# A change to a kernel

A Trainium2 kernel in Tile for eight cores. Each change is traced through the code before it is run; then its result is given, and at the end why.

## The inputs

From the reference program:

~~~python
D_MODEL = 1024
BATCH = 1
SEQ = 512
DEPTH = 2
CHUNK = 64
N_META = 16
WINDOW = 128
WINDOW_CHUNKS = WINDOW // CHUNK
HEAD_DIM = 64
ATTN_WIDTH = D_MODEL // 2
N_Q_HEADS = ATTN_WIDTH // HEAD_DIM
N_KV_HEADS = max(1, N_Q_HEADS // 4)
GQA_GROUP = N_Q_HEADS // N_KV_HEADS
KV_WIDTH = N_KV_HEADS * HEAD_DIM
ROPE_THETA = 10000.0
POOL_WIDTH = D_MODEL - ATTN_WIDTH
POOL_SIZES = (2, 4, 8, 16)
N_POOL_GROUPS = len(POOL_SIZES)
POOL_GROUP = POOL_WIDTH // N_POOL_GROUPS
IN_WIDTH = ATTN_WIDTH + 2 * KV_WIDTH + POOL_WIDTH
MIX_WIDTH = ATTN_WIDTH + POOL_WIDTH
D_FF = ((8 * D_MODEL // 3 + 127) // 128) * 128
CONV_WIDTH = 3
EPS = 1e-6
NEG_INF = -1e30
kernel_name = "hymba_swa_sink_pool_convffn"
_drawn_inputs = setup_float32
def setup_float32(seed: int = 0) -> dict:
    key = jax.random.key(0)
    ks = jax.random.split(key, 17)
    def nrm(k, shape, scale):
        return scale * jax.random.normal(k, shape, jnp.float32)
    return {
        "x": nrm(ks[0], (BATCH, SEQ, D_MODEL), 1.0),
        "meta_tokens": nrm(ks[1], (N_META, D_MODEL), 1.0),
        "attn_norm_g": 1.0 + nrm(ks[2], (DEPTH, D_MODEL), 0.02),
        "w_in": nrm(ks[3], (DEPTH, D_MODEL, IN_WIDTH), D_MODEL ** -0.5),
        "q_norm_g": 1.0 + nrm(ks[4], (DEPTH, HEAD_DIM), 0.02),
        "k_norm_g": 1.0 + nrm(ks[5], (DEPTH, HEAD_DIM), 0.02),
        "sinks": nrm(ks[6], (DEPTH, N_Q_HEADS), 0.5),
        "w_pool": nrm(ks[7], (DEPTH, N_POOL_GROUPS, POOL_GROUP, POOL_GROUP), POOL_GROUP ** -0.5),
        "pool_scale": 1.0 + nrm(ks[8], (DEPTH, POOL_WIDTH), 0.02),
        "w_out": nrm(ks[9], (DEPTH, MIX_WIDTH, D_MODEL), MIX_WIDTH ** -0.5),
        "ffn_norm_g": 1.0 + nrm(ks[10], (DEPTH, D_MODEL), 0.02),
        "w_gate": nrm(ks[11], (DEPTH, D_MODEL, D_FF), D_MODEL ** -0.5),
        "w_up": nrm(ks[12], (DEPTH, D_MODEL, D_FF), D_MODEL ** -0.5),
        "conv_w": nrm(ks[13], (DEPTH, CONV_WIDTH, D_FF), CONV_WIDTH ** -0.5),
        "conv_b": nrm(ks[14], (DEPTH, D_FF), 0.01),
        "w_down": nrm(ks[15], (DEPTH, D_FF, D_MODEL), D_FF ** -0.5),
    }
def setup_float32(seed=0):
    import zlib
    import numpy as np
    out = dict(_drawn_inputs(seed))
    spreads = {}
    factors = {'attn_norm_g': 3.397,
     'q_norm_g': 8.0,
     'k_norm_g': 8.0,
     'sinks': 8.0,
     'pool_scale': 3.806,
     'ffn_norm_g': 2.938,
     'conv_b': 8.0}
    for name, (base, spread) in spreads.items():
        noise = np.random.default_rng([zlib.crc32(name.encode()), seed]).standard_normal(out[name].shape)
        drawn = base * np.exp(spread * noise) if base else spread * noise
        out[name] = __import__('jax').numpy.asarray(drawn.astype(out[name].dtype))
    for name, factor in factors.items():
        out[name] = (out[name] * factor).astype(out[name].dtype)
    return out
def setup_inputs():
    return {k: jnp.asarray(v).astype(jnp.bfloat16) for k, v in setup_float32(0).items()}
~~~

## The kernel

This version passes the check below. Parts that the changes do not touch are left out, as marked.

~~~python
import numpy as np
import ml_dtypes
from concourse import mybir
import concourse.bass as bass
from concourse.replica_groups import PhysicalAddress, get_dma_mask_from_physical, logical_to_physical_core_id
F32 = mybir.dt.float32
BF = mybir.dt.bfloat16
F16 = mybir.dt.float16
ACT = mybir.ActivationFunctionType
ALU = mybir.AluOpType
AX = mybir.AxisListType
G8 = [list(range(8))]
CORES = ("core_a", "core_b", "hbm")
DEPTH, D, T, OWN, META, HID = 2, 1024, 80, 64, 16, 352
EPS = 1e-6
POOLS = (2, 4, 8, 16)
HT = (128, 128, 96)
def input_shard_spec():
    return {
        "x": (None, CORES, None),
        "w_gate": (None, None, CORES),
        "w_up": (None, None, CORES),
        "w_down": (None, CORES, None),
        "conv_w": (None, None, CORES),
        "conv_b": (None, CORES),
    }
# ... lines 27 to 66 left out
def kernel(tc, ins, outs):
# ... lines 68 to 72 left out
    with contextlib.ExitStack() as es:
        cst = es.enter_context(tc.sbuf_pool(name="cst", bufs=1))
        wts = es.enter_context(tc.sbuf_pool(name="wts", bufs=1))
        wk = es.enter_context(tc.sbuf_pool(name="wk", bufs=2))
        wk1 = es.enter_context(tc.sbuf_pool(name="wk1", bufs=1))
        psp = es.enter_context(tc.psum_pool(name="psp", bufs=1))
        def ps(shape, dt=F32, *, bank):
            n = 1
            for s in shape[1:]:
                n *= s
            full = psp.tile([128, 512], F32, name=f"ps{bank}")
            ap = full[:] if dt == F32 else full[:].bitcast(dt)
            ap = ap[0:shape[0], 0:n]
            if len(shape) == 3:
                ap = ap.rearrange("p (a b) -> p a b", b=shape[2])
            elif len(shape) == 4:
                ap = ap.rearrange("p (a b c) -> p a b c", b=shape[2], c=shape[3])
            return ap
        mm = nc.tensor.matmul
        V, S, P = nc.vector, nc.scalar, nc.gpsimd
        ET = mybir.EngineType
        es.enter_context(tc.manual_schedule(engines={ET.PE, ET.Activation, ET.DVE, ET.SP}))
        SYNC = mybir.DependencyInfo(mybir.DependencyClass.Sync, mybir.DependencyReason.DATA)
        def after(dma, gate):
            tc.add_manual_dep(dma.ins, gate.ins.name, SYNC, reason="load order")
        def bc(ap, shape):
            return ap.to_broadcast(shape)
        xt = cst.tile([T, D], BF, name="xt")
        eyeb = cst.tile([128, 128], BF, name="eyeb")
        stg = cst.tile([4, 128], BF, name="stg")
        sks = cst.tile([2, 8], BF, name="sks")
        sta = cst.tile([16, 128], BF, name="sta")
        stb = cst.tile([48, 128], BF, name="stb")
# ... lines 106 to 108 left out
        S.dma_start(out=eyeb[:], in_=eyeb_t[:, :])
        S.dma_start(out=sta[:], in_=ins["attn_norm_g"].rearrange("l (k p) -> (l k) p", p=128))
        S.dma_start(out=stg[2:4, 0:64], in_=ins["k_norm_g"][:, :])
        S.dma_start(out=stg[0:2, 0:64], in_=ins["q_norm_g"][:, :])
        S.dma_start(out=sks[:, 0:8], in_=ins["sinks"][:, :])
        pidP = nc.gpsimd.partition_id()
        W = []
        for l in range(DEPTH):
            W.append(dict(
                win=wts.tile([128, 8, 768], BF, name=f"win{l}"),
                wq=wts.tile([128, 8, 4, 2, 64], BF, name=f"wq{l}"),
                wout=wts.tile([128, 8, D], BF, name=f"wout{l}"),
                wpool=wts.tile([128, 4, 128], BF, name=f"wpool{l}"),
                wg=wts.tile([128, 8, 384], BF, name=f"wg{l}"),
                wu=wts.tile([128, 8, HID], BF, name=f"wu{l}"),
                wd=wts.tile([128, 3, D], BF, name=f"wd{l}"),
            ))
        rope = cst.tile([128, 2, T], F32, name="rope")
        amat = cst.tile([T, 4, T], BF, name="amat")
        ahal = cst.tile([16, 4, T], BF, name="ahal")
        mrow = cst.tile([1, 145], BF, name="mrow")
        perm = cst.tile([128, 128], F32, name="perm")
        blk = cst.tile([128, 128], BF, name="blk")
        sel = cst.tile([8, 5, 128], BF, name="sel")
        def ld_kv(l, ks):
            src = ins["w_in"][l].rearrange("(k p) c -> p k c", p=128)
            return nc.sync.dma_start(out=W[l]["win"][:, ks, 0:256], in_=src[:, ks, 512:768])
        def ld_u(l, ks):
            src = ins["w_in"][l].rearrange("(k p) c -> p k c", p=128)
            return nc.sync.dma_start(out=W[l]["win"][:, ks, 256:768], in_=src[:, ks, 768:1280])
        QT = []
        def ld_q(l, ks):
            src = ins["w_in"][l].rearrange("(k p) c -> p k c", p=128)
            i = len(QT)
            qt = wk1.tile([128, 4, 512], BF, name=f"qt{i}", tag=("xall0", "xall1", "ys0", "ys1")[i])
            QT.append(qt)
            return nc.sync.dma_start(out=qt[:], in_=src[:, ks, 0:512])
        def cp_q(l, half, eng):
            ks = slice(4 * half, 4 * half + 4)
            for a in range(2):
                dst = W[l]["wq"][:, ks, :, a, :]
                src = QT[2 * l + half][:, :, 256 * a:256 * a + 256].rearrange("p k (s d) -> p k s d", d=64)
                if eng is S or eng is None and a == 1:
                    S.activation(dst, src, ACT.Copy)
                else:
                    V.tensor_copy(dst, src)
        def ld_wpool(l):
            return nc.sync.dma_start(out=W[l]["wpool"][:], in_=ins["w_pool"][l].rearrange("g c d -> c g d"))
        def ld_wout_hi(l, kk=(4, 6)):
            wo = ins["w_out"][l]
            return [nc.sync.dma_start(out=W[l]["wout"][:, k:k + 2, :], in_=wo[128 * k:128 * k + 256, :].rearrange("(k p) c -> p k c", p=128))
                    for k in kk]
        def ld_wout_lo(l, aa=(0, 1)):
            wo = ins["w_out"][l]
            return [nc.sync.dma_start(out=W[l]["wout"][64 * a:64 * a + 64, 0:4, :],
                                      in_=wo[256 * a:256 * a + 256, :].rearrange("(s d) c -> d s c", d=64)) for a in aa]
        def ld_gu(l):
            return [nc.sync.dma_start(out=W[l][n][:, :, 0:HID], in_=ins[s][l].rearrange("(k p) c -> p k c", p=128))
                    for n, s in (("wg", "w_gate"), ("wu", "w_up"))]
        def ld_d(l):
            return [nc.sync.dma_start(out=W[l]["wd"][:, 0:2, :], in_=ins["w_down"][l, 0:256, :].rearrange("(k p) c -> p k c", p=128)),
                    nc.sync.dma_start(out=W[l]["wd"][0:96, 2, :], in_=ins["w_down"][l, 256:352, :])]
# ... lines 171 to 176 left out
        ld_q(0, K1)
        P.dma_start(out=rope[:], in_=rope_t[bass.ds(pidP, 1)].rearrange("o p a t -> (o p) a t"))
        P.dma_start(out=perm[:], in_=perm_t[:, :])
        P.dma_start(out=blk[:], in_=blk_t[:, :])
        P.dma_start(out=mrow[:], in_=mask_t[bass.ds(pidP, 1)].rearrange("o p t -> (o p) t"))
        P.dma_start(out=sel[:], in_=sel_t[:, :, :])
        P.dma_start(out=amat[:], in_=a_t[bass.ds(pidP, 1)].rearrange("o p a t -> (o p) a t"))
        P.dma_start(out=ahal[:], in_=ah_t[bass.ds(pidP, 1)].rearrange("o p a t -> (o p) a t"))
        P.dma_start(out=stb[16:24, :], in_=ins["pool_scale"].rearrange("l (k p) -> (l k) p", p=128))
        P.dma_start(out=stb[0:16, :], in_=ins["ffn_norm_g"].rearrange("l (k p) -> (l k) p", p=128))
# ... lines 187 to 190 left out
        ones = cst.tile([128, 128], BF, name="ones")
        V.memset(ones[:], 1.0)
        onesd = cst.tile([128, 128], BF, name="onesd")
        V.memset(onesd[:], 1.0 / 128)
        pmx = cst.tile([128, T + 1], BF, name="pmx")
        V.memset(pmx[:], 0.0)
        gat = cst.tile([128, 3, 18], BF, name="gat")
        gat2 = cst.tile([128, 530], BF, name="gat2")
        V.memset(gat[:, :, 0:2], 0.0)
        wz = cst.tile([128, 512], BF, name="wz")
        V.memset(wz[:], 0.0)
        pidV = nc.vector.partition_id()
        kall = cst.tile([128, 9, 64], F16, name="kall")
        vall = cst.tile([64, 9, 128], BF, name="vall")
        uall = cst.tile([16, 9, 512], BF, name="uall")
        V.memset(kall[:, 0, :], 0.0)
        V.memset(vall[:, 0, :], 0.0)
        V.memset(uall[:, 0, :], 0.0)
        def spin(n, bank):
            wp = ps([128, 512], bank=bank)
            for i in range(n):
                mm(wp, lhsT=wz[:, 0:128], rhs=wz[:], start=(i == 0), stop=(i == n - 1))
        spin(5, 0)
        h = wk.tile([128, 8, T], F32, name="h")
        xps = []
        for half in range(2):
            xp = ps([128, 4, T], BF, bank=1 + half)
            for k in range(4):
                kk = half * 4 + k
                nc.tensor.transpose(xp[:, k, :], xt[:, kk * 128:kk * 128 + 128], eyeb[0:T, 0:T])
            xps.append(xp)
        sap = ps([128, 16], BF, bank=3)
        nc.tensor.transpose(sap, sta[:], eyeb[0:16, 0:16])
        spin(3, 4)
        vec = cst.tile([128, 16], F32, name="vec")
        vgs = cst.tile([128, 6], F32, name="vgs")
        V.tensor_copy(vec[:], sap)
        V.tensor_copy(stg[:, 64:128], stg[:, 0:64])
        V.tensor_copy(h[:, 0:4, :], xps[0])
        S.activation(h[:, 4:8, :], xps[1], ACT.Copy)
        qg = cst.tile([128, 2], F32, name="qg")
        snt = cst.tile([8, 2], BF, name="snt")
        vecb = cst.tile([128, 48], F32, name="vecb")
        def late_stg0():
            stp = ps([128, 6], BF, bank=6)
            nc.tensor.transpose(stp[:, 0:4], stg[:], eyeb[0:4, 0:4])
            nc.tensor.transpose(stp[0:8, 4:6], sks[:], eyeb[0:2, 0:2])
            return stp
        def late_stg1(stp):
            V.tensor_copy(vgs[:, 0:4], stp[:, 0:4])
            V.tensor_copy(snt[:], stp[0:8, 4:6])
            V.tensor_scalar(qg[:], vgs[:, 0:2], 0.125, None, op0=ALU.mult)
        def late_vecb():
            sbp = ps([128, 48], BF, bank=2)
            nc.tensor.transpose(sbp, stb[:], eyeb[0:48, 0:48])
            V.tensor_copy(vecb[:], sbp)
        def rms_tiles():
            return wk1.tile([128, 8, T], F16, name="hn"), wk1.tile([128, 8, T], BF, name="sq")
        hn, sq = rms_tiles()
        hg = wk1.tile([128, 8, T], F32, name="hg")
        r1 = wk1.tile([128, T], F32, name="r1")
        S.activation(sq[:, 0:4, :], h[:, 0:4, :], ACT.Square)
        S.activation(sq[:, 4:8, :], h[:, 4:8, :], ACT.Square)
        ms1 = ps([128, T], bank=1)
        for k in range(8):
            mm(ms1, lhsT=ones[:], rhs=sq[:, k, :], start=(k == 0), stop=(k == 7))
        stp = late_stg0()
        spin(5, 4)
        for ks in (K0, K1):
            hii = V.tensor_tensor(hg[:, ks, :], h[:, ks, :], bc(vec[:, ks].unsqueeze(2), [128, 4, T]), ALU.mult)
        S.activation(r1[:], ms1, ACT.Ln, bias=EPS, scale=1.0 / D)
        S.activation(r1[:], r1[:], ACT.Exp, scale=-0.5)
        cp_q(0, 0, V)
        for ks in (K0, K1):
            V.tensor_tensor(hn[:, ks, :], hg[:, ks, :], bc(r1[:].unsqueeze(1), [128, 4, T]), ALU.mult)
        cp_q(0, 1, None)
        late_stg1(stp)
        d = ld_u(0, K0)
        after(d, hii)
        ld_u(0, K1)
        def sinks_and_mask(l):
            sc = [ps([128, 2, 145], bank=6), ps([128, 307], bank=7)]
            sm = sc[1][:, 290:307]
            sc[1] = sc[1][:, 0:290].rearrange("p (a b) -> p a b", b=145)
            for a in range(2):
                for pr in range(2):
                    mm(sc[a][:, pr, 80:145], lhsT=ones[0:1, :], rhs=mrow[:, 80:145], start=(pr == 0), stop=False, skip_group_check=True)
                    mm(sc[a][:, pr, 144:145], lhsT=sel[:, 2 * a + pr, :], rhs=snt[:, l:l + 1], start=False, stop=True, skip_group_check=True)
            mm(sm[:, 16:17], lhsT=sel[:, 4, :], rhs=snt[:, l:l + 1], start=False, stop=True, skip_group_check=True)
            return sc, sm
        for l in range(DEPTH):
            w = W[l]
            last = l == DEPTH - 1
            kp = ps([128, T], bank=0)
            qp = [ps([128, 2, T], bank=2 + i) for i in range(2)]
            def kmm(k):
                mm(kp, lhsT=w["win"][:, k, 0:128], rhs=hn[:, k, :], start=(k == 0), stop=(k == 7))
            def qmm(k, ss=range(4)):
                for s in ss:
                    mm(qp[s // 2][:, s % 2, :], lhsT=w["wq"][:, k, s].rearrange("p a d -> p (a d)"), rhs=hn[:, k, :],
                       start=(k == 0 and s % 2 == 0), stop=(k == 7), skip_group_check=True)
            vp = ps([T, 128], bank=4)
            up = ps([T, 512], bank=5)
            def vmm(k):
                mm(vp, lhsT=hn[:, k, :], rhs=w["win"][:, k, 128:256], start=(k == 0), stop=(k == 7))
            def umm(c):
                for k in range(8):
                    mm(up[:, 256 * c:256 * c + 256], lhsT=hn[:, k, :], rhs=w["win"][:, k, 256 + 256 * c:512 + 256 * c],
                       start=(k == 0 and c == 0), stop=(k == 7), skip_group_check=True)
            ks_ = wk1.tile([128, T], F32, name="ks")
            sqk = wk1.tile([128, T], BF, name="sqk")
            fk = wk1.tile([128, T], F32, name="fk")
            rok = ps([128, T + 1], bank=5)
            mst = rok[0:T, T:T + 1]
            rok = rok[:, 0:T]
            msk = ps([128, T], bank=1)
            for k in range(4):
                kmm(k)
            if last:
                for k in range(4):
                    qmm(k)
            for k in range(4, 8):
                kmm(k)
            S.activation(ks_[:], kp, ACT.Copy, scale=vgs[:, 2 + l:3 + l])
            S.activation(sqk[:], kp, ACT.Square)
            if last:
                ms = ps([128, T], bank=6)
                et = wk1.tile([128, T], BF, name="et")
                rt = wk1.tile([T, 1], F32, name="rt")
                for k in range(8):
                    mm(ms, lhsT=ones[:], rhs=sq[:, k, :], start=(k == 0), stop=(k == 7))
                V.scalar_tensor_tensor(et[:], ms, EPS * D, cr[:], op0=ALU.add, op1=ALU.mult)
                for c in range(2):
                    for k in range(4, 8):
                        qmm(k, (2 * c, 2 * c + 1))
            else:
                for k in range(4):
                    qmm(k)
                for k in range(8):
                    vmm(k)
            mm(rok, lhsT=perm[:], rhs=ks_[:], start=True, stop=True)
            mm(msk, lhsT=blk[:], rhs=sqk[:], start=True, stop=not last)
            if last:
                mm(msk, lhsT=onesd[:], rhs=et[:], start=False, stop=True)
            else:
                sc, sm = sinks_and_mask(0)
                for c in range(2):
                    for k in range(4, 8):
                        qmm(k, (2 * c, 2 * c + 1))
            ebias = 0.0 if last else EPS
            if not last:
                S.activation(fk[:], msk, ACT.Ln, bias=ebias)
                S.activation(fk[:], fk[:], ACT.Exp, scale=-0.5)
            t1k = wk1.tile([128, T], F32, name="t1k")
            t2k = wk1.tile([128, T], F32, name="t2k")
            kf = wk1.tile([128, 144], F16, name="kf")
            def kfin():
                V.tensor_tensor(t2k[:], rok, rope[:, 1, :], ALU.mult)
                V.tensor_tensor(t1k[:], t1k[:], t2k[:], ALU.add)
                return V.tensor_tensor(kf[:, 0:80], t1k[:], fk[:], ALU.mult)
            V.tensor_tensor(t1k[:], ks_[:], rope[:, 0, :], ALU.mult)
            if l == 0:
                kfi = kfin()
            qs = wk1.tile([128, 4, T], F32, name="qs")
            sqq = wk1.tile([128, 4, T], BF, name="sqq")
            t1 = wk1.tile([128, 4, T], F32, name="t1")
            t2 = wk1.tile([128, 4, T], F32, name="t2")
            fq = wk1.tile([128, 4, T], F32, name="fq")
            CP = (slice(0, 2), slice(2, 4))
            roq = []
            msq = []
            for c in range(2):
                S.activation(qs[:, CP[c], :], qp[c], ACT.Copy, scale=qg[:, l:l + 1])
                S.activation(sqq[:, CP[c], :], qp[c], ACT.Square)
                V.tensor_tensor(t1[:, CP[c], :], qs[:, CP[c], :], bc(rope[:, 0:1, :], [128, 2, T]), ALU.mult)
                if last and c == 0:
                    V.tensor_tensor(t2k[:], rok, rope[:, 1, :], ALU.mult)
            for c in range(2):
                roq.append(ps([128, 2, T], bank=c))
                mm(roq[c], lhsT=perm[:], rhs=qs[:, CP[c], :], start=True, stop=True)
                V.tensor_tensor(t2[:, CP[c], :], roq[c], bc(rope[:, 1:2, :], [128, 2, T]), ALU.mult)
                if last and c == 0:
                    V.tensor_tensor(t1k[:], t1k[:], t2k[:], ALU.add)
                msq.append(ps([128, 2, T], bank=2 + c))
                mm(msq[c], lhsT=blk[:], rhs=sqq[:, CP[c], :], start=True, stop=not last)
                if last:
                    mm(msq[c], lhsT=onesd[:], rhs=bc(et[:].unsqueeze(1), [128, 2, T]), start=False, stop=True)
            if last:
                S.activation(fk[:], msk, ACT.Ln, bias=ebias)
            S.activation(fq[:, CP[0], :], msq[0], ACT.Ln, bias=ebias)
            if last:
                S.activation(fk[:], fk[:], ACT.Exp, scale=-0.5)
                kfi = V.tensor_tensor(kf[:, 0:80], t1k[:], fk[:], ALU.mult)
            S.activation(fq[:, CP[1], :], msq[1], ACT.Ln, bias=ebias)
            for c in range(2):
                S.activation(fq[:, CP[c], :], fq[:, CP[c], :], ACT.Exp, scale=-0.5)
            if last:
                mm(mst, lhsT=et[0:1, :], rhs=ones[0:1, 0:1], start=True, stop=True)
                S.activation(rt[:], mst, ACT.Ln, scale=1.0 / EPS)
                S.activation(rt[:], rt[:], ACT.Exp, scale=-0.5)
                for k in range(8):
                    vmm(k)
            umm(0)
            if last:
                sc, sm = sinks_and_mask(1)
            us = wk1.tile([T, 512], BF, name="us")
            qf = wk1.tile([128, 4, 64], F16, name="qf")
            qm = wk1.tile([128, 4, META], F16, name="qm")
            vs = wk1.tile([T, 128], BF, name="vs")
            for c in range(2):
                V.tensor_tensor(t1[:, CP[c], :], t1[:, CP[c], :], t2[:, CP[c], :], ALU.add)
            for c in range(2):
                V.tensor_tensor(qf[:, CP[c], :], t1[:, CP[c], 0:64], fq[:, CP[c], 0:64], ALU.mult)
            with tc.collective(replica_groups=G8, shared_outs=[kall[:], vall[:]], sems=2) as cc:
                ik = cc.remote_dma_broadcast_einops(kall[:, 1:9, :], kf[:, 0:64], remote_sem=cc.sems[1], repeat="R p f -> S p R f")
                cc.wait_inc(cc.sems[1], ik, acquire=[kall[:]])
                V.tensor_copy(kf[:, 80:144], kall[:, bass.ds(pidV, 1), :].squeeze(1))
                V.tensor_tensor(qm[:], t1[:, :, 64:80], fq[:, :, 64:80], ALU.mult)
                if last:
                    V.tensor_scalar(vs[:], vp, rt[:], None, op0=ALU.mult)
                else:
                    V.tensor_copy(vs[:], vp)
                iv = cc.remote_dma_broadcast_einops(vall[:, 1:9, :], vs[0:64, :], remote_sem=cc.sems[0], repeat="R p f -> S p R f")
                cc.wait_inc(cc.sems[0], iv, acquire=[vall[:]])
            vpr = wk1.tile([64, 128], BF, name="vpr")
            upr = uall[:, bass.ds(pidT, 1), :].squeeze(1)
            if l == 0:
                late_vecb()
            S.activation(us[:, 0:256], up[:, 0:256], ACT.Copy, scale=rt[:] if last else 1.0)
            negm = wk1.tile([128, 5], F32, name="negm")
            for a in range(2):
                A = slice(64 * a, 64 * a + 64)
                for pr in range(2):
                    mm(sc[a][:, pr, 0:144], lhsT=qf[A, 2 * pr:2 * pr + 2, :].rearrange("p s t -> p (s t)"), rhs=kf[A, :],
                       start=False, stop=True, skip_group_check=True)
            for a in range(2):
                A = slice(64 * a, 64 * a + 64)
                mm(sm[A, 0:16], lhsT=qm[A].rearrange("p s t -> p (s t)"), rhs=kf[A, 64:80], start=False, stop=True, skip_group_check=True)
            umm(1)
            pj = wk1.tile([128, 4, 145], BF, name="pj")
            den = wk1.tile([128, 5], F32, name="den")
            for a in range(2):
                V.tensor_reduce(negm[:, 2 * a:2 * a + 2], sc[a], AX.X, ALU.max, negate=True)
            V.tensor_reduce(negm[:, 4:5], sm, AX.X, ALU.max, negate=True)
            for j in range(4):
                S.activation(pj[:, j, :], sc[j // 2][:, j % 2, :], ACT.Exp, bias=negm[:, j:j + 1], accum_out=den[:, j:j + 1])
            S.activation(pmx[:, 64:81], sm, ACT.Exp, bias=negm[:, 4:5], accum_out=den[:, 4:5])
            usi = S.activation(us[:, 256:512], up[:, 256:512], ACT.Copy, scale=rt[:] if last else 1.0)
            with tc.collective(replica_groups=G8, shared_outs=[uall[:]], sems=1) as cc:
                iu = cc.remote_dma_broadcast_einops(uall[:, 1:9, :], us[48:64, :], remote_sem=cc.sems[0], repeat="R p f -> S p R f")
                cc.wait_inc(cc.sems[0], iu, acquire=[uall[:]])
            if l == 0:
                d = ld_wpool(0)
                after(d, kfi)
                ld_wout_lo(0)
                d = ld_wout_hi(0)
                after(d[0], usi)
                ld_gu(0)
            else:
                d = ld_gu(1)
                after(d[0], usi)
                ld_d(1)
            pp = ps([128, 4, T], bank=5)
            pds = wk1.tile([128, 4, T], BF, name="pds")
            mix = wk1.tile([128, 8, T], BF, name="mix")
            pt = [None, None]
            pt2 = [None, None]
            pts = wk1.tile([T, 5, 128], BF, name="pts")
            pts2 = wk1.tile([64, 4, 128], BF, name="pts2")
            pmn = wk1.tile([128, T], BF, name="pmn")
            OP = ((0, 4), (4, 6), (6, 8))
            def outp(hf, ks):
                a, b = OP[hf]
                for k in ks:
                    for m in range(a, b):
                        mm(ops[hf][:, m - a, :], lhsT=w["wout"][:, k, 128 * m:128 * m + 128], rhs=mix[:, k, :],
                           start=(k == 0 and m == a), stop=(k == 7), skip_group_check=True)
            def pv(a):
                A = slice(64 * a, 64 * a + 64)
                mm(opa[a][A, :, 0:64], lhsT=vs[:, A], rhs=pts[:, 2 * a:2 * a + 2, :], start=True, stop=False)
                mm(opa[a][A, :, 0:64], lhsT=vpr[:, A], rhs=pts2[:, 2 * a:2 * a + 2, :], start=False, stop=True)
            def nrm(j):
                a, i = j // 2, j % 2
                V.tensor_scalar(pj[:, j, 0:144], pj[:, j, 0:144], rcp[:, j:j + 1], None, op0=ALU.mult)
                if i == 0:
                    pt[a] = ps([T, 2 + a, 128], BF, bank=(1, 4)[a])
                    pt2[a] = ps([64, 2, 128], BF, bank=(2, 0)[a])
                nc.tensor.transpose(pt[a][:, i, :], pj[:, j, 0:80], eyeb[:])
                nc.tensor.transpose(pt2[a][:, i, :], pj[:, j, 80:144], eyeb[:])
            def pcopy(a):
                if a == 0:
                    S.activation(pts[:, 0:2, :], pt[a], ACT.Copy)
                else:
                    V.tensor_copy(pts[:, 2:5, :], pt[a])
                S.activation(pts2[:, 2 * a:2 * a + 2, :], pt2[a], ACT.Copy)
            rcp = wk1.tile([128, 5], F32, name="rcp")
            def rec(j):
                V.reciprocal(rcp[:, j:j + 1], den[:, j:j + 1])
            rec(0)
            nrm(0)
            rec(1)
            nrm(1)
            rec(2)
            nrm(2)
            rec(3)
            rec(4)
            nrm(3)
            V.tensor_scalar(pmn[:], pmx[:, 0:T], rcp[:, 4:5], None, op0=ALU.mult)
            nc.tensor.transpose(pt[1][:, 2, :], pmn[:], eyeb[:])
            pcopy(0)
            V.tensor_copy(vpr[:], vall[:, bass.ds(pidV, 1), :].squeeze(1))
            pcopy(1)
            opa = [ps([128, 4, T], bank=6), ps([128, 4, T], bank=7)]
            ops = [ps([128, n, T], bank=q) for n, q in ((4, 1), (2, 2), (2, 4))]
            for g in range(4):
                mm(pp[:, g, :], lhsT=us[:, 128 * g:128 * g + 128], rhs=amat[:, g, :], start=(g == 0), stop=False, skip_group_check=True)
            pv(0)
            pv(1)
            for c in range(2):
                A = slice(64 * c, 64 * c + 64)
                mm(opa[c][A, :, 64:80], lhsT=vs[:, A], rhs=pts[:, 4, A], start=True, stop=True)
            V.tensor_copy(mix[0:64, 0:4, :], opa[0][0:64])
            S.activation(mix[64:128, 0:4, :], opa[1][64:128], ACT.Copy)
            for g in range(4):
                mm(pp[:, g, :], lhsT=upr[:, 128 * g:128 * g + 128], rhs=ahal[:, g, :], start=False, stop=True, skip_group_check=True)
            S.activation(pds[:], pp, ACT.Copy)
            outp(0, (0, 1, 2, 3))
            yp = ps([128, 4, T], bank=3)
# ... lines 519 to 523 left out
            h2 = wk1.tile([128, 8, T], F32, name="h2")
            for hf in range(3):
                outp(hf, (4, 5, 6, 7))
            sq2 = wk1.tile([128, 8, T], BF, name="sq2", tag="sq")
            hg2 = wk1.tile([128, 8, T], F32, name="hg2", tag="hg")
            ms2 = ps([128, T], bank=3)
            for hf, (a, b) in enumerate(OP):
                ks = slice(a, b)
                V.tensor_tensor(h2[:, ks, :], h[:, ks, :], ops[hf], ALU.add)
                S.activation(sq2[:, ks, :], h2[:, ks, :], ACT.Square)
                for k in range(a, b):
# ... lines 535 to 539 left out
            h = h2
            spin(6, 5)
            r2 = wk1.tile([128, T], F32, name="r2")
            S.activation(r2[:], ms2, ACT.Ln, bias=EPS, scale=1.0 / D)
            S.activation(r2[:], r2[:], ACT.Exp, scale=-0.5)
            S.preload_act_table_set("gelu_and_others")
            xh = [wk1.tile([128, 4, 64], BF, name=f"xh{i}") for i in range(2)]
            xm = wk1.tile([128, 8, META], BF, name="xm")
            xall = [wk1.tile([128, 8, 256], BF, name=f"xall{i}") for i in range(2)]
# ... lines 549 to 556 left out
            if not last:
                gr = wk1.tile([128, 8, T], F32, name="gr")
                cr = wk1.tile([128, T], F32, name="cr")
                V.tensor_tensor(gr[:], bc(r2[:].unsqueeze(1), [128, 8, T]), bc(vec[:, 8:16].unsqueeze(2), [128, 8, T]), ALU.mult)
                V.scalar_tensor_tensor(cr[:], r2[:], EPS / D, r2[:], op0=ALU.mult, op1=ALU.mult)
                d = ld_d(0)
                after(d[0], xmi)
                ld_q(1, K0)
                ld_q(1, K1)
# ... lines 566 to 568 left out
                ld_u(1, K1)
                ld_wpool(1)
            else:
                oall = [wts.tile([64, 8, 128 * n], BF, name=f"oall{i}", tag=("win0", "wg0", "wu0", "wout0")[i]) for i, n in enumerate((2, 2, 2, 2))]
                for o in oall:
                    P.memset(o[:].rearrange("p r f -> p (r f)").bitcast(F32), 0.0)
            PC = ((0, 4), (4, 6), (6, 8)) if last else ((0, 4), (4, 7), (7, 8))
            gps = [ps([128, 512], bank=i) for i in range(6)]
            def gmm(j, i):
                wt = w["wg"] if j < 3 else w["wu"]
                cs = slice(128 * (j % 3), 128 * (j % 3) + (64 if j == 5 else 128))
                xv = xall[i][:].rearrange("p r (k t) -> p k r t", k=4)
                for k in range(4):
                    first, end = i == 0 and k == 0, i == 1 and k == 3
                    if j == 5:
                        for c in range(2):
                            mm(gps[5][64 * c:64 * c + 64, 0:256], lhsT=wt[:, 4 * i + k, cs], rhs=xv[:, k, 4 * c:4 * c + 4], start=first, stop=end)
                    else:
                        mm(gps[j], lhsT=wt[:, 4 * i + k, cs], rhs=xv[:, k], start=first, stop=end)
            cw = lambda j, i: vecb[0:HT[j], 24 + 6 * j + 3 * l + i:25 + 6 * j + 3 * l + i]
            cb = lambda j: vecb[0:HT[j], 42 + 2 * j + l:43 + 2 * j + l]
            mps = ps([128, 6, META], bank=6)
            for j in range(3 if last else 6):
                wt = w["wg"] if j < 3 else w["wu"]
                n = HT[j % 3]
                cs = slice(128 * (j % 3), 128 * (j % 3) + n)
                for k in range(8):
                    mm(mps[0:n, j, :], lhsT=wt[:, k, cs], rhs=xm[:, k, :], start=(k == 0), stop=(k == 7))
            S.activation(gat[:, 0:2, 2:18], mps[:, 0:2, :], ACT.Copy)
            S.activation(gat[0:96, 2, 2:18], mps[0:96, 2, :], ACT.Copy)
            S.activation(gat2[0:96, 16:18], mps[0:96, 2, 14:16], ACT.Copy)
            S.activation(w["wg"][:, :, 352:384], w["wu"][:, :, 320:352], ACT.Copy)
            b2 = wk1.tile([128, 2, 2], F32, name="b2")
# ... lines 602 to 604 left out
            dg = wk1.tile([128, 3, 128], BF, name="dg")
# ... lines 606 to 609 left out
            hid = wk1.tile([128, 3, 528], BF, name="hid")
            if not last:
                cm = wk1.tile([128, 3, META], F32, name="cm")
                gm = wk1.tile([128, 3, META], F32, name="gm")
# ... lines 614 to 624 left out
            for j in range(6):
                gmm(j, 0)
                if j == 3 and not last:
                    ym = wk1.tile([128, 8, META], BF, name="ym")
                    ymr = wk1.tile([128, 8, 128], BF, name="ymr")
# ... lines 630 to 641 left out
            c1 = [wk1.tile([128, 512], F32, name=f"c1{j}") for j in range(2)]
            cps = ps([128, 512], bank=6)
            def evac(j):
                if j < 2:
                    S.activation(c1[j][:], gps[j], ACT.Copy, scale=cw(j, 2))
                else:
                    return S.activation(gat2[0:96, 18:530], gps[2][0:96, :], ACT.Copy)
            def gelu(j):
                n = HT[j]
                ge[j] = wk.tile([128, 512], BF, name="ge")
                src = c1[j][0:n, :] if j < 2 else cps[0:n, :]
                S.activation(ge[j][0:n, :], src, ACT.Gelu, bias=cb(j))
            def pconv(j):
                n = HT[j]
                for i in range(3):
                    mm(cps[0:n, :], lhsT=dg[0:n, i, 0:n], rhs=gat2[0:n, 16 + i:528 + i], start=(i == 0), stop=(i == 2))
            def vconv(j):
                V.scalar_tensor_tensor(c1[j][:, 1:512], gps[j][:, 0:511], cw(j, 1), c1[j][:, 1:512], op0=ALU.mult, op1=ALU.add)
                V.scalar_tensor_tensor(c1[j][:, 2:512], gps[j][:, 0:510], cw(j, 0), c1[j][:, 2:512], op0=ALU.mult, op1=ALU.add)
                V.tensor_tensor(c1[j][:, 0:2], c1[j][:, 0:2], b2[:, j, :], ALU.add)
            def hmul(j, part=0):
                if j < 2:
                    V.tensor_tensor(hid[:, j, 16:528], ge[j][:], gps[3 + j], ALU.mult)
                elif part == 0:
                    V.tensor_tensor(hid[64:96, 2, 16:528], ge[2][64:96, :], gps[2][96:128, :], ALU.mult)
                else:
                    for c in range(2):
                        V.tensor_tensor(hid[0:64, 2, 16 + 256 * c:272 + 256 * c], ge[2][0:64, 256 * c:256 * c + 256],
                                        gps[5][64 * c:64 * c + 64, 0:256], ALU.mult)
            evac(0)
            evac(1)
            g2i = evac(2)
            if not last:
                d = ld_wout_lo(1)
                after(d[0], g2i)
                ld_wout_hi(1, (4,))
            vconv(0)
            gmm(3, 1)
# ... lines 680 to 691 left out
            if not last:
                h3 = wk.tile([128, 8, T], F32, name="h")
                ysm = wk1.tile([128, 128], F32, name="ysm")
            ys = [wk1.tile([128, 8, b - a, 64], BF, name=f"ys{i}" if i == 0 else f"ys{i}_{l}", tag=f"ys{i}") for i, (a, b) in enumerate(PC)]
            yr = [wk1.tile([128, 8, 64 * (b - a)], BF, name=f"yr{i}_{l}", tag=f"yr{i}") for i, (a, b) in enumerate(PC)]
            yps = {}
            def dmm(m, js):
                if m not in yps:
                    yps[m] = ps([128, 512], bank=(0, 1, 7, 2, 3, 4, 5)[m])
                for j in js:
                    n = HT[j]
                    mm(yps[m], lhsT=w["wd"][0:n, j, 128 * m:128 * m + 128], rhs=hid[0:n, j, 16:528], start=(j == 0), stop=(j == 2))
            def yev(m):
                i = [q for q, (a, b) in enumerate(PC) if a <= m < b][0]
                dst = ys[i][:, :, m - PC[i][0], :]
                src = yps[m].rearrange("p (s t) -> p s t", t=64)
                if m == 7:
                    S.activation(dst[:, 0:4], src[:, 0:4], ACT.Copy)
                    V.tensor_copy(dst[:, 4:8], src[:, 4:8])
                elif m % 2 == 0:
                    S.activation(dst, src, ACT.Copy)
                else:
                    V.tensor_copy(dst, src)
            for m in range(4):
# ... lines 716 to 724 left out
            for c in range(2):
# ... lines 726 to 730 left out
                if c == 0:
                    S.activation(dst, y7.rearrange("p (s t) -> p s t", t=64), ACT.Copy)
                else:
                    V.tensor_copy(dst, y7.rearrange("p (s t) -> p s t", t=64))
            so = [y[:] for y in yr]
            with tc.collective(replica_groups=G8, shared_outs=so, sems=len(so)) as cc:
                inc = []
                def rs_send(i):
                    inc.append(cc.remote_dma_broadcast_einops(yr[i][:], ys[i][:].rearrange("p s m t -> p s (m t)"), remote_sem=cc.sems[i],
                                                              rearrange="R p S f -> S p R f"))
                def rs_wait(i):
                    cc.wait_inc(cc.sems[i], inc[i], acquire=[yr[i][:]])
# ... lines 743 to 748 left out
            if not last:
                hn, sq = rms_tiles()
                def hsum(i):
                    a, b = PC[i]
                    sump = ps([128, b - a, 64], bank=(5, 4, 1)[i])
                    for r in range(8):
                        mm(sump, lhsT=eyeb[:], rhs=yr[i][:, r, :].rearrange("p (m t) -> p m t", t=64), start=(r == 0), stop=(r == 7))
                    V.tensor_tensor(h3[:, a:b, 0:64], h[:, a:b, 0:64], sump, ALU.add)
                def hnorm(i):
                    ks = slice(*PC[i])
                    S.activation(sq[:, ks, :], h3[:, ks, :], ACT.Square)
                    return V.tensor_tensor(hn[:, ks, :], h3[:, ks, :], gr[:, ks, :], ALU.mult)
                V.tensor_reduce(ysm[:], ymr[:].rearrange("p r f -> p f r"), AX.X, ALU.add)
                V.tensor_tensor(h3[:, :, 64:80], h[:, :, 64:80], ysm[:].rearrange("p (m t) -> p m t", t=META), ALU.add)
                hsum(0)
                h0i = hnorm(0)
                d = ld_wout_hi(1, (6,))
                after(d[0], h0i)
                hsum(1)
                hsum(2)
                hnorm(1)
                hnorm(2)
                h = h3
            else:
                FQ = ((0, 2), (2, 4), (4, 6), (6, 8))
                fin = []
                fm = []
                def fsum(q):
                    a, b = FQ[q]
                    i = (0, 0, 1, 2)[q]
                    c = 64 * (a - PC[i][0])
                    sump = ps([128, 2, 64], bank=1 + q)
                    for r in range(8):
                        mm(sump, lhsT=eyeb[:], rhs=yr[i][:, r, c:c + 128].rearrange("p (m t) -> p m t", t=64), start=(r == 0), stop=(r == 7))
                    fm.append(wk1.tile([128, 2, 64], BF, name=f"fm{q}", tag=("qf", "vpr", "vs", "qm")[q]))
                    V.tensor_tensor(fm[q][:], h[:, a:b, 0:64], sump, ALU.add)
                def ftr(q):
                    ft = ps([64, 2, 128], BF, bank=(5, 6, 7, 5)[q])
                    for m in range(2):
                        nc.tensor.transpose(ft[:, m, :], fm[q][:, m, :], eyeb[:])
                    fin.append(wk1.tile([64, 256], BF, name=f"fin{q}", tag=("us", "pds", "mix", "qs")[q]))
                    S.activation(fin[q][:].rearrange("p (a b) -> p a b", b=128), ft, ACT.Copy)
                fsum(0)
                fsum(1)
# ... lines 793 to 815 left out
~~~

## The check

Each version is built for the chip and then run in the instruction-level simulator with its race detector on. The run must end, and the outputs must be finite and agree with the reference within bounds. A version can fail by a data race, a semaphore race, a deadlock, NaN or inf, wrong values, a read of memory that it has not written, or a refusal by the build. The simulator fills memory that was never written with NaN and refuses most reads of bytes that still belong to an earlier tile. Tile gives a tile its slot at its first write; tiles of one tag take their slots in the order in which the code first writes them, while other ready work may be reordered; a deadlock over slots is found when the kernel is built. The race detector takes semaphore waits and drains, with what follows from them, as order. Queue order serves between TensorE's matmuls and transposes, except in the row-tile case below; on another engine it does not order a compute instruction's write after an earlier compute instruction's read, whatever the distance. It also counts as data races, when nothing orders them, two engines on one PSUM bank and 32-partition quadrant, reads included; two matmuls from different row tiles of one tiling mode into one bank and quadrant; and two Pool instructions in which different Q7 cores both read or both write the same 16 partitions, the cores being counted from each operand's start partition. A wait on an engine's compute instruction covers its earlier compute instructions. Most reads of SBUF or PSUM bytes last written under another tensor's name are refused, padding included.

## Change 1, to the kernel above

~~~diff
--- before.py
+++ after.py
@@ -197,6 +197,10 @@
         gat = cst.tile([128, 3, 18], BF, name="gat")
         gat2 = cst.tile([128, 530], BF, name="gat2")
         V.memset(gat[:, :, 0:2], 0.0)
+        vpr = cst.tile([T, 128], BF, name="vpr")
+        pts2 = cst.tile([T, 4, 128], BF, name="pts2")
+        V.memset(vpr[:], 0.0)
+        V.memset(pts2[:], 0.0)
         wz = cst.tile([128, 512], BF, name="wz")
         V.memset(wz[:], 0.0)
         pidV = nc.vector.partition_id()
@@ -255,7 +259,7 @@
         for k in range(8):
             mm(ms1, lhsT=ones[:], rhs=sq[:, k, :], start=(k == 0), stop=(k == 7))
         stp = late_stg0()
-        spin(5, 4)
+        spin(3, 4)
         for ks in (K0, K1):
             hii = V.tensor_tensor(hg[:, ks, :], h[:, ks, :], bc(vec[:, ks].unsqueeze(2), [128, 4, T]), ALU.mult)
         S.activation(r1[:], ms1, ACT.Ln, bias=EPS, scale=1.0 / D)
@@ -263,11 +267,11 @@
         cp_q(0, 0, V)
         for ks in (K0, K1):
             V.tensor_tensor(hn[:, ks, :], hg[:, ks, :], bc(r1[:].unsqueeze(1), [128, 4, T]), ALU.mult)
-        cp_q(0, 1, None)
         late_stg1(stp)
         d = ld_u(0, K0)
         after(d, hii)
         ld_u(0, K1)
+        ld_wpool(0)
         def sinks_and_mask(l):
             sc = [ps([128, 2, 145], bank=6), ps([128, 307], bank=7)]
             sm = sc[1][:, 290:307]
@@ -289,8 +293,8 @@
                 for s in ss:
                     mm(qp[s // 2][:, s % 2, :], lhsT=w["wq"][:, k, s].rearrange("p a d -> p (a d)"), rhs=hn[:, k, :],
                        start=(k == 0 and s % 2 == 0), stop=(k == 7), skip_group_check=True)
-            vp = ps([T, 128], bank=4)
             up = ps([T, 512], bank=5)
+            vp = ps([T, 128], bank=4) if not last else None
             def vmm(k):
                 mm(vp, lhsT=hn[:, k, :], rhs=w["win"][:, k, 128:256], start=(k == 0), stop=(k == 7))
             def umm(c):
@@ -314,7 +318,7 @@
             S.activation(ks_[:], kp, ACT.Copy, scale=vgs[:, 2 + l:3 + l])
             S.activation(sqk[:], kp, ACT.Square)
             if last:
-                ms = ps([128, T], bank=6)
+                ms = ps([128, T], bank=4)
                 et = wk1.tile([128, T], BF, name="et")
                 rt = wk1.tile([T, 1], F32, name="rt")
                 for k in range(8):
@@ -348,6 +352,8 @@
                 V.tensor_tensor(t2k[:], rok, rope[:, 1, :], ALU.mult)
                 V.tensor_tensor(t1k[:], t1k[:], t2k[:], ALU.add)
                 return V.tensor_tensor(kf[:, 0:80], t1k[:], fk[:], ALU.mult)
+            if l == 0:
+                cp_q(0, 1, V)
             V.tensor_tensor(t1k[:], ks_[:], rope[:, 0, :], ALU.mult)
             if l == 0:
                 kfi = kfin()
@@ -357,6 +363,7 @@
             t2 = wk1.tile([128, 4, T], F32, name="t2")
             fq = wk1.tile([128, 4, T], F32, name="fq")
             CP = (slice(0, 2), slice(2, 4))
+            rq = ps([128, 4, T], bank=0)
             roq = []
             msq = []
             for c in range(2):
@@ -366,21 +373,19 @@
                 if last and c == 0:
                     V.tensor_tensor(t2k[:], rok, rope[:, 1, :], ALU.mult)
             for c in range(2):
-                roq.append(ps([128, 2, T], bank=c))
+                roq.append(rq[:, CP[c], :])
                 mm(roq[c], lhsT=perm[:], rhs=qs[:, CP[c], :], start=True, stop=True)
                 V.tensor_tensor(t2[:, CP[c], :], roq[c], bc(rope[:, 1:2, :], [128, 2, T]), ALU.mult)
-                if last and c == 0:
-                    V.tensor_tensor(t1k[:], t1k[:], t2k[:], ALU.add)
                 msq.append(ps([128, 2, T], bank=2 + c))
                 mm(msq[c], lhsT=blk[:], rhs=sqq[:, CP[c], :], start=True, stop=not last)
                 if last:
                     mm(msq[c], lhsT=onesd[:], rhs=bc(et[:].unsqueeze(1), [128, 2, T]), start=False, stop=True)
-            if last:
-                S.activation(fk[:], msk, ACT.Ln, bias=ebias)
+                    if c == 0:
+                        V.tensor_tensor(t1k[:], t1k[:], t2k[:], ALU.add)
+                        S.activation(fk[:], msk, ACT.Ln, bias=ebias)
+                        S.activation(fk[:], fk[:], ACT.Exp, scale=-0.5)
+                        kfi = V.tensor_tensor(kf[:, 0:80], t1k[:], fk[:], ALU.mult)
             S.activation(fq[:, CP[0], :], msq[0], ACT.Ln, bias=ebias)
-            if last:
-                S.activation(fk[:], fk[:], ACT.Exp, scale=-0.5)
-                kfi = V.tensor_tensor(kf[:, 0:80], t1k[:], fk[:], ALU.mult)
             S.activation(fq[:, CP[1], :], msq[1], ACT.Ln, bias=ebias)
             for c in range(2):
                 S.activation(fq[:, CP[c], :], fq[:, CP[c], :], ACT.Exp, scale=-0.5)
@@ -388,11 +393,10 @@
                 mm(mst, lhsT=et[0:1, :], rhs=ones[0:1, 0:1], start=True, stop=True)
                 S.activation(rt[:], mst, ACT.Ln, scale=1.0 / EPS)
                 S.activation(rt[:], rt[:], ACT.Exp, scale=-0.5)
+                vp = ps([T, 128], bank=4)
                 for k in range(8):
                     vmm(k)
             umm(0)
-            if last:
-                sc, sm = sinks_and_mask(1)
             us = wk1.tile([T, 512], BF, name="us")
             qf = wk1.tile([128, 4, 64], F16, name="qf")
             qm = wk1.tile([128, 4, META], F16, name="qm")
@@ -409,10 +413,9 @@
                 if last:
                     V.tensor_scalar(vs[:], vp, rt[:], None, op0=ALU.mult)
                 else:
-                    V.tensor_copy(vs[:], vp)
+                    vsi = V.tensor_copy(vs[:], vp)
                 iv = cc.remote_dma_broadcast_einops(vall[:, 1:9, :], vs[0:64, :], remote_sem=cc.sems[0], repeat="R p f -> S p R f")
                 cc.wait_inc(cc.sems[0], iv, acquire=[vall[:]])
-            vpr = wk1.tile([64, 128], BF, name="vpr")
             upr = uall[:, bass.ds(pidT, 1), :].squeeze(1)
             if l == 0:
                 late_vecb()
@@ -433,17 +436,20 @@
                 V.tensor_reduce(negm[:, 2 * a:2 * a + 2], sc[a], AX.X, ALU.max, negate=True)
             V.tensor_reduce(negm[:, 4:5], sm, AX.X, ALU.max, negate=True)
             for j in range(4):
+                if j == 3:
+                    S.activation(pmx[:, 64:81], sm, ACT.Exp, bias=negm[:, 4:5], accum_out=den[:, 4:5])
                 S.activation(pj[:, j, :], sc[j // 2][:, j % 2, :], ACT.Exp, bias=negm[:, j:j + 1], accum_out=den[:, j:j + 1])
-            S.activation(pmx[:, 64:81], sm, ACT.Exp, bias=negm[:, 4:5], accum_out=den[:, 4:5])
+            spin(2, 3)
             usi = S.activation(us[:, 256:512], up[:, 256:512], ACT.Copy, scale=rt[:] if last else 1.0)
             with tc.collective(replica_groups=G8, shared_outs=[uall[:]], sems=1) as cc:
                 iu = cc.remote_dma_broadcast_einops(uall[:, 1:9, :], us[48:64, :], remote_sem=cc.sems[0], repeat="R p f -> S p R f")
                 cc.wait_inc(cc.sems[0], iu, acquire=[uall[:]])
             if l == 0:
-                d = ld_wpool(0)
-                after(d, kfi)
-                ld_wout_lo(0)
-                d = ld_wout_hi(0)
+                d = ld_wout_lo(0)
+                after(d[0], kfi)
+                d = ld_wout_hi(0, (4,))
+                after(d[0], vsi)
+                d = ld_wout_hi(0, (6,))
                 after(d[0], usi)
                 ld_gu(0)
             else:
@@ -456,7 +462,6 @@
             pt = [None, None]
             pt2 = [None, None]
             pts = wk1.tile([T, 5, 128], BF, name="pts")
-            pts2 = wk1.tile([64, 4, 128], BF, name="pts2")
             pmn = wk1.tile([128, T], BF, name="pmn")
             OP = ((0, 4), (4, 6), (6, 8))
             def outp(hf, ks):
@@ -482,7 +487,7 @@
                     S.activation(pts[:, 0:2, :], pt[a], ACT.Copy)
                 else:
                     V.tensor_copy(pts[:, 2:5, :], pt[a])
-                S.activation(pts2[:, 2 * a:2 * a + 2, :], pt2[a], ACT.Copy)
+                S.activation(pts2[0:64, 2 * a:2 * a + 2, :], pt2[a], ACT.Copy)
             rcp = wk1.tile([128, 5], F32, name="rcp")
             def rec(j):
                 V.reciprocal(rcp[:, j:j + 1], den[:, j:j + 1])
@@ -491,14 +496,15 @@
             rec(1)
             nrm(1)
             rec(2)
+            spin(1, 3)
             nrm(2)
-            rec(3)
             rec(4)
-            nrm(3)
             V.tensor_scalar(pmn[:], pmx[:, 0:T], rcp[:, 4:5], None, op0=ALU.mult)
             nc.tensor.transpose(pt[1][:, 2, :], pmn[:], eyeb[:])
+            rec(3)
+            nrm(3)
             pcopy(0)
-            V.tensor_copy(vpr[:], vall[:, bass.ds(pidV, 1), :].squeeze(1))
+            V.tensor_copy(vpr[0:64, :], vall[:, bass.ds(pidV, 1), :].squeeze(1))
             pcopy(1)
             opa = [ps([128, 4, T], bank=6), ps([128, 4, T], bank=7)]
             ops = [ps([128, n, T], bank=q) for n, q in ((4, 1), (2, 2), (2, 4))]
@@ -760,6 +766,7 @@
                     return V.tensor_tensor(hn[:, ks, :], h3[:, ks, :], gr[:, ks, :], ALU.mult)
                 V.tensor_reduce(ysm[:], ymr[:].rearrange("p r f -> p f r"), AX.X, ALU.add)
                 V.tensor_tensor(h3[:, :, 64:80], h[:, :, 64:80], ysm[:].rearrange("p (m t) -> p m t", t=META), ALU.add)
+                sc, sm = sinks_and_mask(1)
                 hsum(0)
                 h0i = hnorm(0)
                 d = ld_wout_hi(1, (6,))
@@ -780,7 +787,7 @@
                     sump = ps([128, 2, 64], bank=1 + q)
                     for r in range(8):
                         mm(sump, lhsT=eyeb[:], rhs=yr[i][:, r, c:c + 128].rearrange("p (m t) -> p m t", t=64), start=(r == 0), stop=(r == 7))
-                    fm.append(wk1.tile([128, 2, 64], BF, name=f"fm{q}", tag=("qf", "vpr", "vs", "qm")[q]))
+                    fm.append(wk1.tile([128, 2, 64], BF, name=f"fm{q}", tag=("qf", "vs", "qm", "fm3")[q]))
                     V.tensor_tensor(fm[q][:], h[:, a:b, 0:64], sump, ALU.add)
                 def ftr(q):
                     ft = ps([64, 2, 128], BF, bank=(5, 6, 7, 5)[q])
~~~

### Trace

1. The diff, hunk by hunk.
 - `vpr` and `pts2` become `cst` tiles of 80 rows, zeroed by V.
 - The spin in the prologue drops from 5 to 3 (bank 4).
 - `cp_q(0, 1, None)` leaves the prologue; `ld_wpool(0)` joins it.
 - For the last layer `vp` is made later, and `ms` moves from bank 6 to bank 4.
 - `cp_q(0, 1, V)` reappears inside the layer loop, after `kfin` is defined, under `if l == 0`.
 - `roq` becomes two halves of one tile `rq` in bank 0; the last layer's `fk` and `kf` work moves into the c == 0 trip.
 - `sinks_and_mask(1)` moves from layer 1 to the tail of layer 0 (banks 6 and 7).
 - `vsi` names the copy of `vp`; the `wk1` tile `vpr` goes.
 - The `pmx` Exp moves before j == 3; `spin(2, 3)` is added.
 - The layer 0 loads are regated on `kfi`, `vsi` and `usi`.
 - `pts2` in `wk1` goes, and its copy writes `pts2[0:64, ...]`.
 - `spin(1, 3)` is added; `rec(4)`, the `pmn` work and `rec(3)` are reordered.
 - The `vpr` copy writes rows 0:64.
 - `fm` tags become qf, vs, qm, fm3.

2. `vpr` and `pts2`. `pv` contracts `lhsT=vpr[:, A]` with `rhs=pts2[:, 2 * a:2 * a + 2, :]`, both now 80 rows. Are rows 64:80 written? The two memsets write them once, and later copies touch only 0:64, so those rows add 0 times 0 in both layers. The copy from `pt2[a]` is [64, 2, 128] to [64, 2, 128]. This closes on `V.memset(vpr[:], 0.0)` and `V.memset(pts2[:], 0.0)`.

3. The prologue. `ld_wpool(0)` writes `W[0]["wpool"]`, a tile with its own name and no earlier reader. Fewer spins change no data, since no instruction reads the spin tile.

4. The moved `cp_q(0, 1, ...)`. With half = 1 it has `ks = slice(4, 8)` and writes `W[0]["wq"][:, 4:8, :, a, :]` for a = 0, 1. Which printed instruction is the first to read those bytes? `qmm(k)` takes `lhsT=w["wq"][:, k, s].rearrange("p a d -> p (a d)")`.
 The l = 0 trip runs in this order. `kmm(0..3)`, then `kmm(4..7)`, read `win`. In the `else` branch `for k in range(4): qmm(k)` reads `wq` rows k = 0..3, written by `cp_q(0, 0, V)` in the prologue. `vmm(0..7)` follows, then `rok` and `msk`. Next comes `sc, sm = sinks_and_mask(0)`, followed by `for c in range(2): for k in range(4, 8): qmm(k, (2 * c, 2 * c + 1))`.
 Those are 16 matmuls: k = 4, 5, 6, 7 with s = 0, 1, then the same k with s = 2, 3. Only after them come `ebias`, the `fk` activations, the tiles `t1k`, `t2k`, `kf`, the body of `kfin`, and then the new `cp_q(0, 1, V)`.

5. Can anything put the copy ahead of those reads? Dependencies are tracked in traced order. At the matmul k = 4, s = 0, the only printed write to `W[0]["wq"]` is rows 0..3. The later copy therefore gets a write-after-read edge: it must wait for the 16 matmuls. PE and DVE are also both in the `manual_schedule` set. There is no semaphore by which PE could wait for the copy, and no race to win: the reads come first on every schedule.
 Could another writer exist? `ld_q(0, K1)` writes the staging tile `qt1`, not `wq`. Lines 171 to 176 and 187 to 190 are left out, but the block removed was the printed call that filled these rows, and its replacement is the late one.

6. What do the 16 matmuls read? `wq0` is a uniquely named tile in `wts` (bufs=1). Its slot is granted at the first write, `cp_q(0, 0, V)`, so the tile is placed, while the k = 4..7 part has never been written. The simulator holds NaN there. The read at k = 4 is thus of memory that was never written. Left to run, `qp[0]` would become NaN and so would `qs`. This is a certain failure in the first layer.

7. `rq`. [128, 4, 80] F32 is 1280 bytes, within one bank of 2 KiB. The second `mm(roq[1], start=True)` clears the bits of the whole bank while `roq[0]` sits in it. Does that harm `roq[0]`? The PSUM page of the Trainium skill states that `first_mm` clears bits and not data, and `roq[0]` is a closed group. V's read of `roq[0]` against PE's write of `roq[1]` is one tensor and one bank, which is serialised. In the last layer V then does the `t1k` add and `kf`, which waits for S's Exp of `fk`; S waits only for `msk`, issued earlier. No cycle forms.

8. `sinks_and_mask(1)` in layer 0's tail holds banks 6 and 7 until layer 1's Exps. The printed allocations in between use 5, 4, 1 (`hsum`), 0, 2, 3, 5, 1 and 4 (`ms`, then `vp`). Moving `ms` off bank 6 is what keeps the seeded scores intact. `vp` is created after `ms` and first written after it, so the bank 4 order holds.

9. The softmax reorder. `rec(4)` reads `den[:, 4:5]`, written by the `pmx` Exp, now ahead of j == 3. `pt[1]` exists from `nrm(2)`, before `transpose(pt[1][:, 2, :], ...)`. Every column of `pt[1]` is written before `pcopy(1)`. Bank 3 at `spin(2, 3)` last held `msq[1]`, read by S's Ln; the spin waits for that release. `yp` takes the bank afterwards.

10. The `fm` tags. Each tile is 256 bytes, and the tag `fm3` is new. These are small, and the earlier tenants `qf`, `vs` and `qm` of layer 1 have finished by then. The regated loads wait on instructions that do not need `wout`.

11. Weighing. The remaining hunks close. The one fault is in step 4: 16 layer 0 matmuls read `wq0` rows 4..7 before the line that fills them, on every schedule. The forecast is a read of never-written memory; the same event could also be reported as NaN, which ranks second.

Verdict before the run: it reads memory that it has not written, or goes out of bounds (chance of passing: 3 in 100).

### Result

The version read memory that it had not written, or went out of bounds.

~~~text
concourse.bass_interp.WorkerFailure: Worker process crashed during simulation: 1 (exit code 1), 2 (exit code 1), 3 (exit code 1), 4 (exit code 1), 5 (exit code 1), 6 (exit code 1), 7 (exit code 1), 8 (exit code 1)
Worker 1 raised RuntimeError: Attempt to read data for sbuf tensor wq0_128 (id: 13) accessed memory that's uninitialized
(The other workers' errors are in this exception's `raised`, and on stderr.)
~~~

## Trying a fix

Steps 4 to 6 found this fault: the message's `wq0_128` is layer 0's `wq` tile, whose k = 4..7 part `cp_q(0, 1, V)` fills too late. The copy must be traced before the second `qmm` loop; there it keeps its place in V's queue.

~~~diff
--- before.py
+++ after.py
@@ -338,4 +338,5 @@
                 mm(msk, lhsT=onesd[:], rhs=et[:], start=False, stop=True)
             else:
+                cp_q(0, 1, V)
                 sc, sm = sinks_and_mask(0)
                 for c in range(2):
@@ -353,6 +354,4 @@
                 V.tensor_tensor(t1k[:], t1k[:], t2k[:], ALU.add)
                 return V.tensor_tensor(kf[:, 0:80], t1k[:], fk[:], ALU.mult)
-            if l == 0:
-                cp_q(0, 1, V)
             V.tensor_tensor(t1k[:], ks_[:], rope[:, 0, :], ALU.mult)
             if l == 0:
~~~

Both halves of the copy now precede their 16 readers in traced order, so each matmul gets a wait on V. No V instruction lies between the two positions, and the copy needs only the staged load, so no cycle forms. No tile or semaphore is added. What remains is a second fault that the crash hid, in the moved seeds of banks 6 and 7 or the 80-row `pv` operands; these looked closed. Chance of passing: 84 in 100.

The patched version passed the check.

The run confirms that the patched version passes; it was not run on a chip. The patch cures the fault, since the copy now comes before its readers in the code. It gives up no hunk of the change: the copy stays out of the prologue and keeps its place in V's queue, and the matmuls wait only for data that they need. The try says that each matmul gets a wait on V; in fact the first of the 16 reads bytes of both halves of the copy, so its wait covers the 15 that follow it in TensorE's queue. No run tested the other hunks alone, so none is proven singly.

## Why change 1 failed

The rule that decides the case is that a matmul's read of a tile needs an earlier traced write to its bytes. It rests on the code's order and on the result: Tile draws its edges in traced order, so a writer traced after a reader is held behind it. Before the change, `cp_q(0, 1, None)` in the prologue protected the reads.

On a chip (not run) the matmuls would contract whatever SBUF held there instead of half the query weights, so layer 0's queries would be wrong.

The trace in hindsight. The forecast was right. Steps 4 and 6 decided it; the count of 4 values of k times 4 of s is 16, as stated. Step 5 rests partly on left-out lines, which it names; the result settles that doubt. The recount of `rq`, 4 times 80 times 4 bytes, is 1280, as stated. The patched version keeps the other hunks, so its pass agrees with the closings in steps 2 and 7 to 10, without testing any hunk alone. Step 8 gives a wrong reason in one sentence: with `ms` left in bank 6, its tile would have waited for the slot of the seeded scores, whose readers come after `ms`, so the fault avoided is a deadlock over slots at the build and not a loss of the scores.

To carry over. When a copy that fills part of a tile is moved later in a Tile kernel, list every reader of those rows and check that the copy is still traced before the first one; a writer placed after a reader is ordered behind it.
